# A change to a kernel

A Trainium2 kernel in raw Bass. Each change is traced through the code before it is run; then its result is given, and at the end why.

## The inputs

From the reference program:

~~~python
D_MODEL = 1024
BATCH = 1
SEQ = 512
DEPTH = 2
CHUNK = 64
N_EVEN = (DEPTH + 1) // 2
N_ODD = DEPTH // 2
LRU_WIDTH = 512
LRU_BLOCKS = 8
LRU_BLOCK = LRU_WIDTH // LRU_BLOCKS
LRU_CONV = 4
LRU_C = 8.0
SB_HEADS = 8
SB_HEAD_DIM = 64
SB_WIDTH = SB_HEADS * SB_HEAD_DIM
SB_QBLOCK = 128
EVEN_IN = 2 * LRU_WIDTH + 3 * SB_WIDTH
EVEN_MIX = LRU_WIDTH + SB_WIDTH
SW_HEADS = 16
SW_KV_HEADS = 4
SW_GROUPS = SW_HEADS // SW_KV_HEADS
SW_HEAD_DIM = 64
SW_WINDOW = 128
SW_WINDOW_CHUNKS = SW_WINDOW // CHUNK
ODD_IN = (SW_HEADS + 2 * SW_KV_HEADS) * SW_HEAD_DIM
ROPE_THETA = 10000.0
D_FF = 2816
FFN_CONV = 3
RMS_EPS = 1e-6
kernel_name = "hybrid_rglru_stickbreak_swa_convffn"
~~~

The reference program's inputs, by name, type and shape:

~~~text
x: float32 [1, 512, 1024]
positions: int32 [1, 512]
even_w_in: float32 [1, 1024, 2560]
even_conv_w: float32 [1, 4, 512]
even_conv_b: float32 [1, 512]
lru_w_a: float32 [1, 8, 64, 64]
lru_b_a: float32 [1, 8, 64]
lru_w_x: float32 [1, 8, 64, 64]
lru_b_x: float32 [1, 8, 64]
lru_lambda: float32 [1, 512]
even_w_out: float32 [1, 1024, 1024]
odd_w_qkv: float32 [1, 1024, 1536]
odd_sinks: float32 [1, 16]
odd_w_o: float32 [1, 1024, 1024]
ffn_w_up: float32 [2, 1024, 5632]
ffn_conv_w: float32 [2, 3, 5632]
ffn_conv_b: float32 [2, 5632]
ffn_w_down: float32 [2, 2816, 1024]
norm_mix_pre: float32 [2, 1024]
norm_mix_post: float32 [2, 1024]
norm_ffn_pre: float32 [2, 1024]
norm_ffn_post: float32 [2, 1024]
~~~

## The kernel

This version passes the check below. Parts that the changes do not touch are left out, as marked.

~~~python
from contextlib import ExitStack
import numpy as np
import concourse.bass as bass
from concourse import mybir
F32 = mybir.dt.float32
F32R = mybir.dt.float32r
BF16 = mybir.dt.bfloat16
I32 = mybir.dt.int32
ALU = mybir.AluOpType
ACT = mybir.ActivationFunctionType
AX = mybir.AxisListType
P = 128
T = 512
D = 1024
DT = D // P
TT = T // P
LRU = 512
LT = LRU // P
HD = 64
SB_HEADS = 8
PAIRS = SB_HEADS // 2
F = 2816
FT = F // P
CHUNK = 64
NCH = T // CHUNK
KV = 4
EPS = 1e-6
SCALE = HD ** -0.5
MASKED = -1e30
RING = 3
UK = 8
DOWN_K = [(0, 8), (8, 16), (16, FT)]
N_IN, N_OUT, N_UP, N_DOWN, N_QKV = 10, 4, FT, 4 * len(DOWN_K), 6
U_IN = 0
U_OUT = [N_IN, 0]
U_UP = [U_OUT[0] + N_OUT, 0]
U_DOWN = [U_UP[0] + N_UP, 0]
U_QKV = U_DOWN[0] + N_DOWN
# ... lines 39 to 41 left out
N_UNITS = U_DOWN[1] + N_DOWN
G_SHIFT = N_DOWN - 4
HALF = T // 2
N_BOUNDARY = 3
V_CONV = 64
V_CONVB, V_BA, V_BX, V_LAM = V_CONV + 16, V_CONV + 20, V_CONV + 24, V_CONV + 28
V_ROWS0 = V_LAM + 4
V_ROWSF = 4 * 2 * FT
def group_of(u):
    shift = 0
    for layer in range(2):
        if u >= U_DOWN[layer] + N_DOWN:
            shift += G_SHIFT
        elif u >= U_DOWN[layer]:
            return U_DOWN[layer] - shift + (u - U_DOWN[layer]) // len(DOWN_K)
    return u - shift
G_QKV = group_of(U_QKV)
G_OUT1 = group_of(U_OUT[1])
U_V = U_QKV + 2
ROPE_UNITS = [U_QKV + j for j in (0, 1, 3, 4, 5)]
U_LAST_OUT = U_OUT[1] + 3
OWN_SLOT = U_UP + [U_LAST_OUT]
SW_STEPS = 2 * KV
HALVED = {U_UP[0], U_UP[0] + 1, U_QKV, U_QKV + 1, U_UP[1], U_UP[1] + 1}
def post_squares(bi):
    return 8 * bi
def post_sums(bi):
    return (0, 9, 9 + 5)[bi]
def pre_sums(p):
    return (DT - 1) * p
def a_halves(bi):
    return (0, 3, 4)[bi]
def full_tiles(bi):
    return (0, 1, 4)[bi]
def evacuated(g):
    return g + 1 - N_IN if g < G_QKV else g + 1 - N_IN - N_QKV
def dmas_of(u):
    for layer in range(2):
        if U_UP[layer] <= u < U_DOWN[layer]:
            return 2
    return 1
def slot(u):
    if u in OWN_SLOT:
        return RING + OWN_SLOT.index(u)
    return (u - sum(u > x for x in OWN_SLOT)) % RING
def slot_before(u):
    return max((v for v in range(u) if slot(v) == slot(u)), default=-1)
def loaded_at(u):
    return 16 * sum(dmas_of(v) for v in range(2, u + 1) if slot(v) == slot(u))
def build(nc, io, out):
    es = ExitStack()
    def sem(name):
        return es.enter_context(nc.semaphore(name))
    base = (nc.sbuf_base + 31) // 32 * 32
    where = [base]
    def at(name, shape, dt, offset):
        return nc.alloc_sbuf_tensor_at(name, shape, dt, offset=offset)
    def size(shape, dt):
        n = 2 if dt == BF16 else 4
        for s in shape[1:]:
            n *= s
        return (n + 31) // 32 * 32
    def place(name, shape, dt):
        t = at(name, shape, dt, where[0])
        where[0] += size(shape, dt)
        return t
# ... lines 108 to 115 left out
    hx_hi = place("hx_hi", [P, DT, T], F32R)
    hx_lo_f32 = at("hx_lo_f32", [P, DT, T], F32, where[0])
    hx_lo = place("hx_lo", [P, DT, T], F32R)
# ... lines 119 to 151 left out
    def inbig(name, shape, dt):
        t = at(name, shape, dt, big.at_)
        big.at_ += size(shape, dt)
        assert big.at_ <= where[0], name
        return t
    SPAN = sum(T - P * j for j in range(TT))
    OFF = [0, T, 2 * T, T + (T - P)]
# ... lines 159 to 213 left out
    ps = es.enter_context(nc.psum_tensor("ps", [P, 8 * T], F32))
    def bank(b, n=1):
        return ps[:, T * b:T * (b + n)]
    OUT0_BANKS = [6, 0, 4, 2]
    def last_tokens(t):
        b0 = group_banks(group_of(U_DOWN[1] + 9))
        return bank((b0, 6, b0 + 1, 7)[t])[:, 0:256]
    def tokens_of(h):
        return slice(HALF * h, HALF * h + HALF)
    def halves(t):
        return t.rearrange("p (h c) -> p h c", h=2)
    def out_tile(u, b0, b):
        if u in HALVED:
            return bank(b0, 2).rearrange("p (h b c) -> p b h c", h=2, b=2)[:, b]
        return halves(bank(b0 + b))
    def group_banks(g):
        if g == G_QKV + N_QKV - 1:
            return 0
        if g >= G_OUT1:
            return (2, 0, 4)[(g - N_IN) % 3]
        if N_IN <= g < N_IN + N_OUT:
            return OUT0_BANKS[g - N_IN]
        return 2 * (g % 3) if g < N_IN else 2 * ((g - N_IN) % 3)
    def out_half_bank(u, h):
        return bank((6, 3)[h] if u == U_LAST_OUT else group_banks(group_of(u)) + h)
    S_BANKS, T_BANK, O_BANK = 4, 6, 7
    def half_bank(n):
        return n if n < 4 else 6 + n % 2
    def gate_bank(g):
        return bank(g % 3)
    SB_OUT = 3
    def sb_set(h):
        return 3 * (h % 2)
# ... lines 247 to 251 left out
    first_hi, first_lo, pregain_in = sem("first_hi"), sem("first_lo"), sem("pregain_in")
    w_loaded = [sem(f"w_loaded{s}") for s in range(RING + 3)]
    w_hi_done, w_lo_done, unit_done, group_evac = (sem(n) for n in (
        "w_hi_done", "w_lo_done", "unit_done", "group_evac"))
    half_mm, half_evac = sem("half_mm"), sem("half_evac")
    zeroed, consts_cast, vec_mm, vec_done, xt_mm, xt_copied = (sem(n) for n in (
        "zeroed", "consts_cast", "vec_mm", "vec_done", "xt_mm", "xt_copied"))
    hx_hi_done, hx_ready, post_t, x_new, m_first = (sem(n) for n in (
        "hx_hi_done", "hx_ready", "post_t", "x_new", "m_first"))
# ... lines 261 to 284 left out
    PHASES = [U_IN, U_OUT[0], U_UP[0], U_DOWN[0], U_QKV, U_OUT[1], U_UP[1], U_DOWN[1]]
    FFN_TAPS = V_ROWS0
    def ffn_vec(layer, what, j):
        return FFN_TAPS + V_ROWSF * layer + 2 * FT * what + j
    def gain(which, layer, i):
        c = 16 * which + 8 * layer + i
        return vec[:, c:c + 1]
    def col(c):
        return vec[:, bass.ds(c, 1)] if not isinstance(c, int) else vec[:, c:c + 1]
    def tile_(t, i):
        return t[:, bass.ds(i, 1), :].rearrange("p a t -> p (a t)") if not isinstance(i, int) else t[:, i, :]
    def sw_kw(s, c):
        return HD if s % 2 == 0 and c == 0 else P
    def by_head(t):
        return t.rearrange("p (h c) -> p h c", h=2)
    def y_tokens(t, s):
        kv, hf = s // 2, s % 2
        return t[:, 2 * kv:2 * kv + 2, HALF * hf:HALF * hf + HALF].rearrange("p g (c t) -> p g c t", t=CHUNK)
    def values_out():
        return bank(O_BANK).rearrange("p (c g t) -> p g c t", c=4, g=2)
    def split_at(layer, u):
        return {0: u + 4, 1: None, 2: None}.get(u - U_UP[layer], u + 2)
    block = es.enter_context(nc.Block())
    def first_piece(n):
        return n % 2, slice(2 * (n // 2), 2 * (n // 2) + 2)
    def piece_signal(n, early, done):
        return done if n >= 6 else early
    def piece_wait(engine, n, early, done):
        if n >= 6:
            engine.wait_ge(done, n - 5)
        else:
            engine.wait_ge(early, n + 1)
    @block.sync
    def _(sp_):
        def slot_free(u, i=None, per=0):
            if i is not None:
                sp_.wait_ge(unit_done, i * per + (u - RING + 1))
            elif slot_before(u) >= 0:
                sp_.wait_ge(unit_done, slot_before(u) + 1)
        def load(u, src, dst=None):
            s = slot(u)
            sp_.dma_start(w_raw[s][:] if dst is None else dst, src).then_inc(w_loaded[s], 16)
        def cols(w, c0, n=2 * P):
            c = slice(c0, c0 + n) if isinstance(c0, int) else bass.ds(c0, n)
            return w[:, c].rearrange("(k p) n -> p k n", p=P)
        def whole(s, k=UK):
            return w_raw[s][:, 0:k].rearrange("p k b n -> p k (b n)")
        def load_cols(u, w, c0):
            slot_free(u)
            load(u, cols(w, c0), whole(slot(u)))
# ... lines 335 to 375 left out
                def swap_halves(i):
                    for b in range(2):
                        sp_.wait_ge(rope_raw, 2 * i + b + 1)
                        for a in range(4):
                            c = a ^ 1
                            sp_.dma_start(rsw[i % 2][b][32 * a:32 * a + 32, :], rp[i % 2][b][32 * c:32 * c + 32, :]).then_inc(rope_sw[i % 2][b], 16)
# ... lines 382 to 405 left out
            def load_up(u, j, i=None):
                slot_free(u, i, RING)
                for b in range(2):
                    load(u, cols(w_up, j * P + F * b, P), w_raw[slot(u)][:, :, b, :])
# ... lines 410 to 434 left out
        def pre_norm(p):
            for i in range(1, DT):
                pool.wait_ge(sq_done, DT * p + i + 1)
                if i == 1:
                    if p:
                        pool.wait_ge(pms_mm, 2 * p)
                    ins = pool.tensor_tensor(sumsq[:], sq[0][:], sq[1][:], ALU.add)
                else:
                    pool.wait_ge(sum_done, pre_sums(p) + i - 1)
                    ins = pool.tensor_tensor(sumsq[:], sumsq[:], sq[i % 2][:], ALU.add)
                ins.then_inc(sum_done, 1)
        def whole_sums(bi, n):
            for i in range(1, n):
                pool.wait_ge(psq_done, post_squares(bi) + i + 1)
                if i == 1:
                    pool.wait_ge(ms_mm, bi + 1)
                    ins = pool.tensor_tensor(sumsq[:], sq[0][:], sq[1][:], ALU.add)
                else:
                    pool.wait_ge(psum_done, post_sums(bi) + i - 1)
                    ins = pool.tensor_tensor(sumsq[:], sumsq[:], sq[i % 3][:], ALU.add)
                ins.then_inc(psum_done, 1)
        def half_sums(bi, h):
            for j in range(2):
                q = 2 + 3 * h + j
                pool.wait_ge(psq_done, post_squares(bi) + q + 1)
                for b in range(2):
                    pool.wait_ge(psum_done, post_sums(bi) + 1 + 4 * h + 2 * j + b)
                    pool.tensor_tensor(sumsq[:, tokens_of(h)], sumsq[:, tokens_of(h)], sq[q % 3][:, tokens_of(b)], ALU.add).then_inc(psum_done, 1)
# ... lines 463 to 470 left out
        half_sums(2, 0)
        half_sums(2, 1)
        pre_norm(3)
    @block.scalar
    def _(act):
        def split_hi(u, k=UK, i=None, per=RING, cnt=0):
            s = slot(u)
            at_ = loaded_at(u)
            act.wait_ge(w_loaded[s], at_ if i is None else i * cnt + at_)
            act.activation(w_hi[s][:, 0:k], w_raw[s][:, 0:k], ACT.Copy).then_inc(w_hi_done, 1)
        def square(p, i, src):
            if i >= 2:
                act.wait_ge(sum_done, pre_sums(p) + max(1, i - 2))
            elif p:
                act.wait_ge(pms_mm, 2 * p)
            act.activation(sq[i % 2][:], src, ACT.Square).then_inc(sq_done, 1)
        def root(p):
            act.wait_ge(ms_mm, p + 1)
            act.activation(std[:], bank(7)[:, 0:TT], ACT.Sqrt, scale=1.0 / D, bias=eps).then_inc(std_done, 1)
        def post_square(bi, q, src):
            if q < 3:
                act.wait_ge(ms_mm, bi + 1)
            elif bi == 1:
                act.wait_ge(psum_done, post_sums(bi) + max(1, q - 3))
            elif q == 7:
                act.wait_ge(pms_mm, 2 * bi + 1)
            else:
                act.wait_ge(psum_done, post_sums(bi) + {3: 1, 4: 1, 5: 3, 6: 5}[q])
            act.activation(sq[q % 3][:], src, ACT.Square).then_inc(psq_done, 1)
        def post_root(bi, h):
            act.wait_ge(pms_mm, 2 * bi + h + 1)
            act.activation(std[:, 2 * h:2 * h + 2], bank(7)[:, 2 * h:2 * h + 2], ACT.Sqrt, scale=1.0 / D, bias=eps).then_inc(pstd_done, 1)
        eps = narrow[:, 9, 0:1]
        def first_split_hi(n):
            u, ks = first_piece(n)
            act.wait_ge(first_in[n], 16)
            act.activation(w_hi[u][:, ks], w_raw[u][:, ks], ACT.Copy).then_inc(piece_signal(n, first_hi, w_hi_done), 1)
        act.dma_start(vrow[0:16, 0, :], io["norm_mix_pre"].rearrange("l (i c) -> (l i) c", c=P)).then_inc(pregain_in, 16)
        act.preload_act_table_set("sqrt_and_others")
        first_split_hi(0)
        for i in range(DT):
            if i == 0:
                act.wait_ge(vec_done, 1)
            act.wait_ge(xt_copied, i + 1)
            act.activation(hx_hi[:, i, :], x[:, i, :], ACT.Identity, scale=gain(0, 0, i)).then_inc(hx_hi_done, 1)
            if i % 2 == 0:
                if i:
                    first_split_hi(i)
                first_split_hi(i + 1)
            square(0, i, x[:, i, :])
        split_hi(2)
        root(0)
        act.wait_ge(setup_v, 1)
        act.activation(narrow[:, 1, 0:LT], narrow[:, 0, 0:LT], ACT.Exp, scale=-1.0).then_inc(setup_a, 1)
        def sines():
            act.wait_ge(setup_v, 3)
            act.activation(sin_t[:], ang[:], ACT.Sin).then_inc(setup_a, 1)
            act.activation(cos_t[:], angc[:], ACT.Sin).then_inc(setup_a, 1)
        def z_of(h):
            return bank(sb_set(h), 3)[:, 0:SPAN]
        def sb_softplus(h):
            act.wait_ge(z_mm, h // 2 + 1)
            if h >= 2:
                act.wait_ge(cum_mm, h - 1)
            t = sp[h % 2]
            act.activation(t[:], z_of(h), ACT.Abs).then_inc(abs_done, 1)
            act.wait_ge(abs_done, h + 1)
            act.activation(t[:], t[:], ACT.Exp, scale=-1.0).then_inc(exp_done, 1)
            act.wait_ge(exp_done, h + 1)
            act.activation(t[:], t[:], ACT.Ln, bias=1.0).then_inc(ln_done, 1)
        def sb_hi(h):
            act.wait_ge(sp_done, h + 1)
            if h >= 2:
                act.wait_ge(av_mm, h // 2)
            act.activation(sp_hi[h % 2][:], sp[h % 2][:], ACT.Copy).then_inc(sp_hi_done, 1)
        def sb_weights(h):
            act.wait_ge(cum_mm, h + 1)
            act.activation(z_s[h % 2][:], z_of(h), ACT.Exp).then_inc(w_done, 1)
        def sb_out(p):
            act.wait_ge(av_mm, p + 1)
            act.activation(yb_hi[:, p, :], bank(SB_OUT), ACT.Copy).then_inc(yb_hi_done, 1)
        def center_tap(t):
            act.wait_ge(half_evac, 6 + t + 1)
            act.activation(xc[:, t, :], (ug, uv)[t % 2][:], ACT.Identity, scale=col(V_CONV + 12 + t),
                           bias=col(V_CONVB + t)).then_inc(xc_center, 1)
        def lru_gates():
            for t in range(LT):
                for b, (dst, bias) in enumerate(((lru_r, V_BA), (lru_i, V_BX))):
                    act.wait_ge(gate_mm, 2 * t + b + 1)
                    act.activation(dst[:, t, :], gate_bank(2 * t + b), ACT.Sigmoid, bias=col(bias + t)).then_inc(gate_act, 1)
            act.wait_ge(setup_v, 2)
            act.wait_ge(gate_act, 2 * LT)
            for t in range(LT):
                act.activation(lru_th[:, t, :], lru_r[:, t, :], ACT.Tanh, scale=plam[:, t:t + 1]).then_inc(lru_act, 1)
            act.preload_act_table_set("natural_log_exp_and_others")
        def lru_decays():
            act.wait_ge(lru_act, LT)
            for t in range(LT):
                act.activation(lru_a[:, t, :], lru_r[:, t, :], ACT.Exp, scale=nlam[:, t:t + 1]).then_inc(lru_act, 1)
        act.preload_act_table_set("natural_log_exp_and_others")
        act.wait_ge(vec_done, 2)
# ... lines 572 to 612 left out
        def whole_squares(bi, i, u):
            for b in range(2):
                if b == 0:
                    act.wait_ge(m_first, full_tiles(bi) + i + 1)
                else:
                    act.wait_ge(unit_done, u + 1)
                post_square(bi, 2 * i + b, bank(group_banks(group_of(u)) + b))
        def half_square(bi, h, j, u):
            if h == 0:
                act.wait_ge(ahalf_mm, a_halves(bi) + j + 1)
            else:
                act.wait_ge(unit_done, u + 1)
            post_square(bi, 6 + h if bi == 1 else 2 + 3 * h + j, out_half_bank(u, h))
        def half_out(bi, h, j, u):
            i = 3 if bi == 1 else 1 + j
            half_square(bi, h, j, u)
            act.activation(m[:, 2 * i:2 * i + 2, tokens_of(h)], halves(out_half_bank(u, h)),
                           ACT.Copy).then_inc(group_evac if h else ahalf_evac, 1)
        def raw(i):
            u = ROPE_UNITS[i]
            act.wait_ge(unit_done, u + 1)
            if i >= 2:
                act.wait_ge(rope_done, 2 * i)
            for b in range(2):
                act.activation(halves(rp[i % 2][b][:]), out_tile(u, group_banks(group_of(u)), b), ACT.Copy,
                               scale=SCALE if i else 1.0).then_inc(rope_raw, 1)
        def boundary(bi, which, layer, last, splits):
            def hi(h, i):
                act.wait_ge(x_new, 2 * DT * bi + DT * h + i + 1)
                act.activation(hx_hi[:, i, tokens_of(h)], x[:, i, tokens_of(h)], ACT.Identity,
                               scale=gain(which, layer, i)).then_inc(hx_hi_done, 1)
            act.preload_act_table_set("sqrt_and_others")
            for j, v in enumerate(last):
# ... lines 646 to 658 left out
            for i in range(DT):
                hi(1, i)
                square(bi + 1, i, x[:, i, :])
                if i == (3 if bi == 1 else 5):
                    split_hi(splits[2])
# ... lines 664 to 666 left out
        def out_projection(layer):
            u = U_OUT[layer]
            whole_squares(2 * layer, 0, u)
            if layer == 0:
                split_hi(u + 3)
            split_hi(u + 4)
        def ffn_up(layer, j, u, i=None):
# ... lines 674 to 676 left out
            if i is not None or j or layer:
                act.wait_ge(prod_done, f)
            act.activation(cg[:], ug[:], ACT.Identity, scale=col(ffn_vec(layer, 2, j)), bias=col(ffn_vec(layer, 3, j))).then_inc(center, 1)
            act.wait_ge(group_evac, evacuated(g) if i is None else i * RING + evacuated(g))
            if i is not None or j or layer:
                act.wait_ge(g_ready, f)
            act.activation(cv[:], uv[:], ACT.Identity, scale=col(ffn_vec(layer, 2, j + FT)), bias=col(ffn_vec(layer, 3, j + FT))).then_inc(center, 1)
            v = split_at(layer, u)
            if v is not None:
# ... lines 686 to 690 left out
        def token_squares(u, mp, b):
            if b == 0:
                act.wait_ge(mtok_mm, mp + 1)
                if mp:
                    act.wait_ge(mtok_sq, TT * mp)
            else:
                act.wait_ge(unit_done, u + 1)
            for t in (2 * b, 2 * b + 1):
                c0 = T * group_banks(group_of(u)) + 256 * t
                act.activation(sq[b][:, 256 * (t % 2):256 * (t % 2) + 256], ps[:, c0:c0 + 256], ACT.Square, accum_out=narrow[:, t, mp:mp + 1]).then_inc(mtok_sq, 1)
        def last_squares(t):
            act.wait_ge(mtok_mm, 3 + t + 1)
            if t == 0:
                act.wait_ge(mtok_sq, TT * 3)
            act.activation(sq[t // 2][:, 256 * (t % 2):256 * (t % 2) + 256], last_tokens(t), ACT.Square,
                           accum_out=narrow[:, t, 3:4]).then_inc(mtok_sq, 1)
            act.wait_ge(tok_sum, t + 1)
            act.activation(std[:, t:t + 1], narrow[:, t, 4:5], ACT.Sqrt, scale=1.0 / D, bias=eps).then_inc(tok_std, 1)
        def ffn(layer):
            for j in range(3):
# ... lines 711 to 748 left out
        for t in range(TT):
            c0 = T * group_banks(group_of(U_V)) + 256 * t
            act.activation(v1[:, t, :], ps[:, c0:c0 + 256], ACT.Identity, scale=rcol[:, t:t + 1]).then_inc(v_raw, 1)
        act.preload_act_table_set("natural_log_exp_and_others")
        split_hi(U_QKV + 5)
        raw(2)
        def sw_exp(s):
            o = 4 * (s % 2)
            act.wait_ge(negm_done, s + 1)
            if s >= 2:
                act.wait_ge(pt_mm, 2 * (s - 1))
            bk = bank(S_BANKS, 2).rearrange("p (e k) -> p e k", k=P)
            for e in range(8):
                kw = sw_kw(s, e % 4)
                act.activation(prob[s % 2][:, e, 0:kw], bk[:, e, 0:kw], ACT.Exp, bias=narrow[:, o, e:e + 1],
                               accum_out=narrow[:, o + 1, e:e + 1]).then_inc(p_done, 1)
            act.wait_ge(sinkm_done, s + 1)
            act.activation(narrow[:, o + 2, 0:8], narrow[:, o + 3, 0:8], ACT.Exp).then_inc(ex_done, 1)
        def sw_copy(s, q):
            act.wait_ge(pt_mm, 2 * s + q + 1)
            if s >= 2:
                act.wait_ge(o_mm, s - 1)
            act.activation(probT[s % 2][:, 4 * q:4 * q + 4, :], bank(T_BANK).rearrange("p (e k) -> p e k", k=P),
                           ACT.Copy).then_inc(pt_copied, 1)
        def sw_out(s):
            act.wait_ge(o_mm, s + 1)
            act.activation(y_tokens(y_hi, s), values_out(), ACT.Copy).then_inc(y_hi_done, 1)
# ... lines 776 to 787 left out
            sw_copy(s, 1)
        sw_out(SW_STEPS - 1)
        out_projection(1)
        boundary(2, 2, 1, [U_OUT[1] + j for j in (1, 2, 3)], [U_UP[1] + j for j in (1, 2, 3)])
        ffn(1)
    @block.vector
    def _(dve):
        def split_lo(u, k=UK, i=None):
            s = slot(u)
            dve.wait_ge(w_hi_done, u + 1 if i is None else i * RING + (u + 1))
            dve.tensor_tensor(w_lo[s][:, 0:k], w_raw[s][:, 0:k], w_hi[s][:, 0:k], ALU.subtract).then_inc(w_lo_done, 1)
        def inverse_rms(p):
            dve.wait_ge(std_done, p + 1)
            if p:
                dve.wait_ge(pdiag_done, 2 * p)
            dve.reciprocal(rcol[:], std[:]).then_inc(rcol_done, 1)
            dve.wait_ge(rcol_done, p + 1)
            for t in range(TT):
                ins = dve.tensor_scalar(diag[:, t, :], ident, rcol[:, t:t + 1], None, ALU.mult)
            ins.then_inc(diag_done, 1)
        def post_inverse(bi, h):
            dve.wait_ge(pstd_done, 2 * bi + h + 1)
            dve.reciprocal(rcol[:, 2 * h:2 * h + 2], std[:, 2 * h:2 * h + 2]).then_inc(prcol_done, 1)
            dve.wait_ge(prcol_done, 2 * bi + h + 1)
            for t in (2 * h, 2 * h + 1):
                ins = dve.tensor_scalar(diag[:, t, :], ident, rcol[:, t:t + 1], None, ALU.mult)
            ins.then_inc(pdiag_done, 1)
        def spread(p):
            dve.wait_ge(bc_mm, p + 1)
            dve.tensor_copy(rbc[:], bank(6 if p else 4)).then_inc(rbc_done, 1)
        dve.memset(narrow[:, 9, 0:1], EPS)
        dve.memset(warm[:], 1.0).then_inc(warm_ready, 1)
        def first_split_lo(n):
            u, ks = first_piece(n)
            piece_wait(dve, n, first_hi, w_hi_done)
            dve.tensor_tensor(w_lo[u][:, ks], w_raw[u][:, ks], w_hi[u][:, ks], ALU.subtract).then_inc(piece_signal(n, first_lo, w_lo_done), 1)
        dve.wait_ge(vec_mm, 1)
        dve.tensor_copy(vec[:, 0:16], bank(5)[:, 0:16]).then_inc(vec_done, 1)
        dve.wait_ge(vec_done, 1)
        for i in range(DT):
            dve.wait_ge(xt_mm, i + 1)
            dve.tensor_copy(x[:, i, :], bank(6 + i % 2)).then_inc(xt_copied, 1)
            if i == 0:
                first_split_lo(0)
            dve.wait_ge(hx_hi_done, i + 1)
            dve.scalar_tensor_tensor(out=hx_lo[:, i, :], in0=x[:, i, :], scalar=gain(0, 0, i), in1=hx_hi[:, i, :],
                                     op0=ALU.mult, op1=ALU.subtract).then_inc(hx_ready, 1)
            if i % 2 == 0:
                if i:
                    first_split_lo(i)
                first_split_lo(i + 1)
            if i == 1:
                dve.wait_ge(const_in, 16)
                dve.tensor_scalar(tri_r[:], tri, -1.0, None, ALU.mult)
                dve.tensor_scalar(ones_r[:], ones, -1.0, None, ALU.mult)
                dve.tensor_copy(ident_r[:], ident)
                dve.tensor_copy(mask_r[:], mask).then_inc(consts_cast, 1)
        dve.wait_ge(vec_mm, 2)
        dve.tensor_copy(vec[:, 16:V_ROWS0 + 2 * V_ROWSF], bank(5)[:, 16:V_ROWS0 + 2 * V_ROWSF]).then_inc(vec_done, 1)
        dve.wait_ge(vec_done, 2)
        lam = vec[:, V_LAM:V_LAM + LT]
        dve.scalar_tensor_tensor(out=narrow[:, 0, 0:LT], in0=lam, scalar=-1.0, in1=lam, op0=ALU.mult, op1=ALU.max).then_inc(setup_v, 1)
        split_lo(2)
        inverse_rms(0)
        spread(0)
        chain = sem("setup_chain")
        made = [0]
        def step(ins):
            made[0] += 1
            ins.then_inc(chain, 1)
            dve.wait_ge(chain, made[0])
        def rotary_angles():
            c1 = 6.28125
            c2 = float(np.float32(np.int64((2 * np.pi - c1) * 2 ** 20) / 2.0 ** 20))
            c3 = float(2 * np.pi - c1 - c2)
            magic = 12582912.0
            pi = float(np.nextafter(np.float32(np.pi), np.float32(0)))
            dve.wait_ge(pos_in, 16)
            step(dve.tensor_copy(ang[:], pos_i[:]))
            step(dve.tensor_scalar(ang[:], ang[:], inv_freq, None, ALU.mult))
            step(dve.tensor_scalar(turns[:], ang[:], float(1 / (2 * np.pi)), magic, ALU.mult, ALU.add))
            step(dve.tensor_scalar(turns[:], turns[:], -magic, None, ALU.add))
            for c in (c1, c2, c3):
                step(dve.scalar_tensor_tensor(out=ang[:], in0=turns[:], scalar=-c, in1=ang[:], op0=ALU.mult, op1=ALU.add))
            step(dve.tensor_scalar(turns[:], ang[:], float(np.pi / 2), -2 * float(np.pi), ALU.is_gt, ALU.mult))
            step(dve.scalar_tensor_tensor(out=angc[:], in0=ang[:], scalar=float(np.pi / 2), in1=turns[:], op0=ALU.add, op1=ALU.add))
            step(dve.tensor_scalar(ang[:], ang[:], pi, -pi, ALU.min, ALU.max))
            dve.tensor_scalar(angc[:], angc[:], pi, -pi, ALU.min, ALU.max).then_inc(setup_v, 1)
        def softplus_lambda():
            e, s, s2, q = (narrow[:, r, 0:LT] for r in (1, 2, 3, 4))
            dve.wait_ge(setup_a, 1)
# ... lines 879 to 890 left out
        def rotary_signs():
            dve.wait_ge(setup_a, 3)
            step(dve.tensor_scalar(sin_t[:], sin_t[:], rope_sign, None, ALU.mult))
            dve.wait_ge(sink_in, 16)
            v = sink_row[:].rearrange("p (k g h) -> p g k h", g=2, h=2)
            for g in range(2):
                step(dve.tensor_copy(sink[64 * g:64 * g + 64, :].rearrange("p (h k) -> p k h", h=2), v[64 * g:64 * g + 64, g]))
            step(dve.tensor_scalar(nsink[:], sink[:], -1.0, None, ALU.mult))
        def z_of(h):
            return bank(sb_set(h), 3)[:, 0:SPAN]
        def sb_softplus(h):
            dve.wait_ge(ln_done, h + 1)
            t = sp[h % 2]
            dve.scalar_tensor_tensor(out=t[:], in0=z_of(h), scalar=0.0, in1=t[:], op0=ALU.max, op1=ALU.add).then_inc(sp_done, 1)
        def sb_lo(h):
            dve.wait_ge(sp_hi_done, h + 1)
            dve.tensor_tensor(sp_lo[h % 2][:], sp[h % 2][:], sp_hi[h % 2][:], ALU.subtract).then_inc(sp_lo_done, 1)
        def sb_out(p):
            dve.wait_ge(yb_hi_done, p + 1)
            dve.tensor_tensor(yb_lo[:, p, :], bank(SB_OUT), yb_hi[:, p, :], ALU.subtract).then_inc(yb_ready, 1)
        def half_done(n):
            if n % 2:
                dve.wait_ge(unit_done, n // 2 + 1)
            else:
                dve.wait_ge(half_mm, n // 2 + 1)
        def evac_q(n, t):
            half_done(n)
            dve.tensor_tensor(qT[:, t, :], bank(half_bank(n)), rbc[:], ALU.mult).then_inc(half_evac, 1)
        def evac_k(n, t):
            half_done(n)
            dve.scalar_tensor_tensor(out=kT[t][:], in0=bank(half_bank(n)), scalar=SCALE, in1=rbc[:],
                                     op0=ALU.mult, op1=ALU.mult).then_inc(half_evac, 1)
        def evac_v(n, c0):
            half_done(n)
            for t in (2 * (n % 2), 2 * (n % 2) + 1):
                ins = dve.tensor_scalar(v0[:, t, c0:c0 + 256], bank(half_bank(n))[:, 256 * (t % 2):256 * (t % 2) + 256], rcol[:, t:t + 1], None, ALU.mult)
            ins.then_inc(half_evac, 1)
        def evac_xr(n, t):
            half_done(n)
            if t >= 2:
                dve.wait_ge(xc_tap, 3 * (t - 1))
            dve.tensor_tensor((ug, uv)[t % 2][:], bank(half_bank(n)), rbc[:], ALU.mult).then_inc(half_evac, 1)
        def taps(t):
            dve.wait_ge(xc_center, t + 1)
            for s in range(1, 4):
                if s > 1:
                    dve.wait_ge(xc_tap, 3 * t + s - 1)
                dve.scalar_tensor_tensor(out=xc[:, t, s:], in0=(ug, uv)[t % 2][:, 0:T - s], scalar=col(V_CONV + 4 * (3 - s) + t),
                                         in1=xc[:, t, s:], op0=ALU.mult, op1=ALU.add).then_inc(xc_tap, 1)
        def evac_gr(n, t):
            half_done(n)
            dve.tensor_tensor(gr[:, t, :], bank(half_bank(n)), rbc[:], ALU.mult).then_inc(half_evac, 1)
        def evac(n):
            u, b = n // 2, n % 2
            if u in (0, 5):
                evac_q(n, 2 * (u == 5) + b)
            elif u in (1, 6):
                evac_k(n, 2 * (u == 6) + b)
            elif u in (2, 7):
                evac_v(n, 256 * (u == 7))
            elif u in (3, 4):
                evac_xr(n, 2 * (u - 3) + b)
            else:
                evac_gr(n, 2 * (u - 8) + b)
# ... lines 955 to 1008 left out
        dve.wait_ge(ya_hi_done, 1)
        dve.tensor_tensor(ya_lo[:], xc[:], ya_hi[:], ALU.subtract).then_inc(ya_ready, 1)
        sb_out(3)
        split_lo(12)
# ... lines 1013 to 1016 left out
        def m_copy(bi, i, u):
            for b in range(2):
                dve.wait_ge(psq_done, post_squares(bi) + 2 * i + b + 1)
                ins = dve.tensor_copy(m[:, 2 * i + b, :], bank(group_banks(group_of(u)) + b))
            ins.then_inc(group_evac, 1)
        def out_projection(layer):
            u = U_OUT[layer]
            m_copy(2 * layer, 0, u)
            if layer == 0:
                split_lo(u + 3)
            split_lo(u + 4)
        def boundary(bi, post, pre, last, splits):
            def normed(h, i):
                j = i // 2 - (4 - len(last))
                if i % 2 == 0 and j >= 0:
                    if h == 0:
                        dve.wait_ge(ahalf_evac, a_halves(bi) + j + 1)
                    else:
                        dve.wait_ge(group_evac, evacuated(group_of(last[j])))
                if i:
                    dve.wait_ge(x_new, 2 * DT * bi + DT * h + i)
                dve.scalar_tensor_tensor(out=bank(6 + h)[:, HALF:T], in0=m[:, i, tokens_of(h)], scalar=gain(*post, i),
                                         in1=bank(6 + h)[:, 0:HALF], op0=ALU.mult, op1=ALU.mult).then_inc(post_t, 1)
            def add(h, i):
                dve.wait_ge(post_t, 2 * DT * bi + DT * h + i + 1)
                dve.tensor_tensor(x[:, i, tokens_of(h)], x[:, i, tokens_of(h)], bank(6 + h)[:, HALF:T], ALU.add).then_inc(x_new, 1)
            def lo(h, i):
                dve.wait_ge(hx_hi_done, DT + 2 * DT * bi + DT * h + i + 1)
                dve.scalar_tensor_tensor(out=hx_lo[:, i, tokens_of(h)], in0=x[:, i, tokens_of(h)], scalar=gain(*pre, i),
                                         in1=hx_hi[:, i, tokens_of(h)], op0=ALU.mult, op1=ALU.subtract).then_inc(hx_ready, 1)
            post_inverse(bi, 0)
            for h in range(2):
# ... lines 1049 to 1072 left out
        def ffn_up(layer, j, u, i=None):
# ... lines 1074 to 1095 left out
            dve.wait_ge(g_hi_done, f + 1)
            dve.tensor_tensor(tile_(g_lo, j), cv[:], tile_(g_hi, j), ALU.subtract).then_inc(g_ready, 1)
        def token_gains(u, mp, b):
            if mp == b == 0:
                dve.wait_ge(last_gain_in, 16)
            dve.wait_ge(mtok_sq, TT * mp + 2 * b + 2)
            ts = slice(2 * b, 2 * b + 2)
            g = last_gain[:, 256 * mp:256 * mp + 256].unsqueeze(1).broadcast_to([P, 2, 256])
            dve.tensor_tensor(m_tok[:, ts, 256 * mp:256 * mp + 256], bank(group_banks(group_of(u)) + b).rearrange("p (t c) -> p t c", t=2),
                              g, ALU.mult).then_inc(mtok_done, 1)
# ... lines 1106 to 1168 left out
        def sink_of(t, s):
            return by_head(t[:])[:, :, s // 2:s // 2 + 1].broadcast_to([P, 2, 4])
# ... lines 1171 to 1202 left out
        def sw_lo(s):
            dve.wait_ge(y_hi_done, s + 1)
            dve.tensor_tensor(y_tokens(y_lo, s), values_out(), y_tokens(y_hi, s), ALU.subtract).then_inc(y_ready, 1)
        dve.tensor_tensor(cos_t[:], cos_t[:], rbc[:], ALU.mult)
        dve.tensor_tensor(sin_t[:], sin_t[:], rbc[:], ALU.mult).then_inc(rope_tables, 1)
# ... lines 1208 to 1231 left out
    def _(pe):
        def three(dst, s_hi, s_lo, r_hi, r_lo, first, last):
            pe.matmul(dst, s_hi, r_hi, start=first, stop=False)
            pe.matmul(dst, s_hi, r_lo, start=False, stop=False)
            return pe.matmul(dst, s_lo, r_hi, start=False, stop=last)
        def unit_ready(u, i=None):
            pe.wait_ge(w_lo_done, u + 1 if i is None else i * RING + (u + 1))
        def banks_free(g, i=None):
            if i is not None:
                pe.wait_ge(group_evac, i * RING + evacuated(g - 3))
            elif g >= 3:
                q = g - G_QKV
                if 3 <= q <= 7:
                    pe.wait_ge(rope_cos, {3: 2, 4: 4, 5: 6, 6: 8, 7: 10}[q])
                elif q == 8:
                    pe.wait_ge(ex_done, SW_STEPS)
                else:
                    pe.wait_ge(group_evac, evacuated(g - 3))
        def weights(u, k, b):
            s = slot(u)
            return w_hi[s][:, k, b, :], w_lo[s][:, k, b, :]
        def columns(u, ks, src, b0, k_first=0, k_last=UK - 1, koff=0, signal_first=False, hooks=None):
            for b in range(2):
                for k in ks:
                    if hooks and (b, k) in hooks:
                        hooks[b, k]()
                    last = three(bank(b0 + b), *weights(u, k, b), src[0][:, k + koff, :], src[1][:, k + koff, :],
                                 k + koff == k_first, k + koff == k_last)
                if signal_first and b == 0:
                    last.then_inc(m_first, 1)
            return last
        def tokens(u, b0, hooks):
            s = slot(u)
            for t in range(TT):
                dst = ps[:, T * b0 + 256 * t:T * b0 + 256 * t + 256]
                tt = slice(P * t, P * t + P)
                for k in range(UK):
                    if (t, k) in hooks:
                        hooks[t, k]()
                    r = [w[s][:, k].rearrange("p b n -> p (b n)") for w in (w_hi, w_lo)]
                    last = three(dst, hx_hi[:, k, tt], hx_lo[:, k, tt], r[0], r[1], k == 0, k == UK - 1)
            return last
        hx = (hx_hi, hx_lo)
        y = (y_hi, y_lo)
        gg = (g_hi, g_lo)
        def mean_square(p):
            if p:
                pe.wait_ge(pstd_done, 2 * p)
            pe.wait_ge(sum_done, pre_sums(p + 1))
            for t in range(TT):
                last = pe.matmul(bank(7)[:, t:t + 1], sumsq[:, P * t:P * t + P], ones[:, 0:1], start=t == 0, stop=t == TT - 1)
            last.then_inc(ms_mm, 1)
        def post_mean_square(bi, h):
            if h:
                pe.wait_ge(pstd_done, 2 * bi + 1)
            else:
                pe.wait_ge(std_done, bi + 1)
            pe.wait_ge(psum_done, post_sums(bi) + (5 if bi == 1 else 5 + 4 * h))
            q = 6 + h if bi == 1 else 4 + 3 * h
            pe.wait_ge(psq_done, post_squares(bi) + q + 1)
            for t in (2 * h, 2 * h + 1):
                c = P * (t - 2 * h)
                srcs = (sumsq[:, P * t:P * t + P], sq[q % 3][:, c:c + P], sq[q % 3][:, HALF + c:HALF + c + P])
                for i, src in enumerate(srcs):
                    last = pe.matmul(bank(7)[:, t:t + 1], src, ones[:, 0:1], start=i == 0 and t == 2 * h, stop=i == 2 and t == 2 * h + 1)
            last.then_inc(pms_mm, 1)
        def post_spread(bi, h):
            pe.wait_ge(pdiag_done, 2 * bi + h + 1)
            if h:
                pe.wait_ge(pstd_done, 2 * bi + 2)
            elif bi == 2:
                pe.wait_ge(ahalf_evac, a_halves(2) + 3)
            pe.matmul(bank(6 + h)[:, 0:HALF], ones, diag[:, 2 * h:2 * h + 2, :].rearrange("p t c -> p (t c)"),
                      start=True, stop=True).then_inc(pbc_mm, 1)
        def spread(n):
            pe.wait_ge(diag_done, n + 1)
            pe.matmul(bank(6 if n else 4), ones, diag[:].rearrange("p t c -> p (t c)"), start=True, stop=True).then_inc(bc_mm, 1)
        def first_two(ready, fill):
            for k in range(UK):
                ready(k)
                if k == UK - 1:
                    fill(k)
                for u in range(2):
                    if u and k < UK - 1:
                        fill(k)
                    for b in range(2):
                        last = three(bank(half_bank(2 * u + b)), *weights(u, k, b), hx_hi[:, k, :], hx_lo[:, k, :], k == 0, k == UK - 1)
                        if k == UK - 1 and b == 0:
                            last.then_inc(half_mm, 1)
                    if k == UK - 1:
                        last.then_inc(unit_done, 1)
        def unit(u, src, i=None, hooks=None):
            g = group_of(u)
            banks_free(g, i)
            unit_ready(u, i)
            columns(u, range(UK), src, group_banks(g), signal_first=src is y, hooks=hooks).then_inc(unit_done, 1)
        def keep_warm(n):
            for _ in range(n):
                pe.matmul(bank(4)[:, 0:HALF], warm[:, 0:P], warm[:], start=True, stop=True)
        pe.wait_ge(warm_ready, 1)
        keep_warm(4)
        pe.wait_ge(ident_in, 16)
        pe.wait_ge(pregain_in, 16)
        pe.transpose(bank(5)[:, 0:16], vrow[0:16, 0, :], ident[0:16, 0:16]).then_inc(vec_mm, 1)
        def turn(i):
            pe.wait_ge(x_loaded[i // 2], 16)
            if i >= 2:
                pe.wait_ge(xt_copied, i - 1)
            for t in range(TT):
                last = pe.transpose(bank(6 + i % 2)[:, P * t:P * t + P], x_in[:, t, P * i:P * i + P], ident)
            last.then_inc(xt_mm, 1)
        def turn_vectors():
            pe.wait_ge(vec_in, 16 * 14)
            pe.wait_ge(vec_done, 1)
            c = 0
            for r, n in enumerate([V_ROWS0] + [4 * FT] * 4):
                last = pe.transpose(bank(5)[:, c:c + n], vrow[0:n, r, :], ident[0:n, 0:n])
                c += n
            last.then_inc(vec_mm, 1)
# ... lines 1351 to 1353 left out
        def fill_start(k):
            if k + 2 < DT:
                turn(k + 2)
            if k == DT - 2:
                turn_vectors()
            if k == DT - 1:
                pe.wait_ge(xt_copied, DT)
                pe.wait_ge(consts_cast, 1)
                mean_square(0)
        def start_ready(k):
            pe.wait_ge(hx_ready, k + 1)
            if k % 2 == 0:
                piece_wait(pe, k, first_lo, w_lo_done)
                piece_wait(pe, k + 1, first_lo, w_lo_done)
        first_two(start_ready, fill_start)
        spread(0)
        pe.wait_ge(vec_done, 2)
        def half(n, between=None):
            u, b = n // 2, n % 2
            dst = bank(half_bank(n))
            if n == 5:
                pe.wait_ge(std_done, 1)
# ... lines 1376 to 1378 left out
            if u in (2, 7):
                for t in (2 * b, 2 * b + 1):
                    tt = slice(P * t, P * t + P)
                    for k in range(UK):
                        r = [w[slot(u)][:, k].rearrange("p b n -> p (b n)") for w in (w_hi, w_lo)]
                        last = three(dst[:, 256 * (t % 2):256 * (t % 2) + 256], hx_hi[:, k, tt], hx_lo[:, k, tt], r[0], r[1], k == 0, k == UK - 1)
            else:
                for k in range(UK):
                    last = three(dst, *weights(u, k, b), hx_hi[:, k, :], hx_lo[:, k, :], k == 0, k == UK - 1)
                    if k == UK - 1:
                        last.then_inc(unit_done if b else half_mm, 1)
# ... lines 1390 to 1393 left out
        def sb_z(p):
# ... lines 1395 to 1399 left out
            for j in (0, 1, 3, 2):
                for e in range(2):
                    rows = slice(HD * e, HD * e + HD)
                    c0 = T * sb_set(e) + OFF[j]
                    pe.matmul(ps[:, c0:c0 + T - P * j], kT[p][rows, P * j:P * j + P], qT[rows, p, P * j:T], start=j != 3, stop=False,
                              skip_group_check=True)
            for j in range(TT):
                for e in range(2):
                    c0 = T * sb_set(e) + OFF[j]
                    last = pe.matmul(ps[:, c0:c0 + P], ident_r[:], mask_r[:], start=False, stop=False, skip_group_check=True)
            last.then_inc(z_mm, 1)
        def sb_cum(h):
            pe.wait_ge(sp_lo_done, h + 1)
            for j in range(TT):
                for jj in range(j, TT):
                    n = T - P * jj
                    c0 = T * sb_set(h) + OFF[j] + P * (jj - j)
                    for part in (sp_hi[h % 2], sp_lo[h % 2]):
                        last = pe.matmul(ps[:, c0:c0 + n], (tri_r if jj == j else ones_r)[:], part[:, OFF[jj]:OFF[jj] + n],
                                         start=False, stop=(jj == TT - 1 and part is sp_lo[h % 2]), skip_group_check=True)
            last.then_inc(cum_mm, 1)
        def sb_av(p):
            pe.wait_ge(w_done, 2 * p + 2)
            if p in (0, 2):
                pe.wait_ge(half_evac, 6 if p == 0 else 16)
            for j in range(TT):
                n = T - P * j
                for e in range(2):
                    c = HD * (2 * p + e)
                    last = pe.matmul(bank(SB_OUT)[HD * e:HD * e + HD, P * j:T], v0[:, j, c:c + HD], z_s[e][:, OFF[j]:OFF[j] + n],
                                     start=j == 0, stop=j == TT - 1, skip_group_check=True)
            last.then_inc(av_mm, 1)
        def lru_gate(g):
            t, b = g // 2, g % 2
            if g == 0:
                pe.wait_ge(gates_in, 64)
            if g >= 3:
                pe.wait_ge(gate_act, g - 2)
            pe.wait_ge(xc_tap, 3 * (t + 1))
            pe.matmul(gate_bank(g), gate_w[:, b, t, :], xc[:, t, :], start=True, stop=True).then_inc(gate_mm, 1)
        def lru_gates(k):
            for g in {2: (0, 1), 3: (2,), 4: (3,), 5: (4,), 6: (5,), 7: (6, 7)}.get(k, ()):
                lru_gate(g)
        def mixer_out(layer, k):
            if layer == 1:
                return y_hi[:, k, :], y_lo[:, k, :]
            return (ya_hi[:, k, :], ya_lo[:, k, :]) if k < LT else (yb_hi[:, k - LT, :], yb_lo[:, k - LT, :])
        def out_whole(layer, ks, first=False, end=False):
            u = U_OUT[layer]
            for k in ks:
                for b in range(2):
                    last = three(bank(group_banks(group_of(u)) + b), *weights(u, k, b), *mixer_out(layer, k),
                                 first and k == ks[0], end and k == ks[-1])
                    if end and k == ks[-1] and b == 0:
                        last.then_inc(m_first, 1)
            if end:
                last.then_inc(unit_done, 1)
        def out_half(layer, j, h, k, first, last):
            u = U_OUT[layer] + j
            hi, lo = mixer_out(layer, k)
            for b in range(2):
                dst = out_half_bank(u, h)[:, tokens_of(b)]
                ins = three(dst, *weights(u, k, b), hi[:, tokens_of(h)], lo[:, tokens_of(h)], first and b == 0, last and b == 1)
            return ins
        def down_half(u, h, k, k0):
            for b in range(2):
                dst = bank(group_banks(group_of(u)) + h)[:, tokens_of(b)]
                ins = three(dst, *weights(u, k - k0, b), g_hi[:, k, tokens_of(h)], g_lo[:, k, tokens_of(h)],
                            k == 0 and b == 0, k == FT - 1 and b == 1)
            return ins
        def first_half(u, h, k):
            for b in range(2):
                dst = bank(group_banks(group_of(u)) + h)[:, tokens_of(b)]
                ins = three(dst, *weights(u, k, b), hx_hi[:, k, tokens_of(h)], hx_lo[:, k, tokens_of(h)], k == 0 and b == 0,
                            k == UK - 1 and b == 1)
            return ins
# ... lines 1476 to 1542 left out
        def first_units(bi, u):
            a_copied, evac = a_halves(bi) + (1 if bi == 1 else 3), evacuated(group_of(u) - 1)
            pe.wait_ge(ahalf_evac, a_copied)
            for j in range(2):
                unit_ready(u + j)
                for k in range(UK):
                    if j == 0 and k == 3:
                        post_mean_square(bi, 1)
                    if j == 0 and k == 6:
                        post_spread(bi, 1)
                    pe.wait_ge(hx_ready, DT + 2 * DT * bi + k + 1)
                    first_half(u + j, 0, k)
            pe.wait_ge(group_evac, evac)
            for k in range(UK):
                pe.wait_ge(hx_ready, 2 * DT + 2 * DT * bi + k + 1)
                for j in range(2):
                    last = first_half(u + j, 1, k)
# ... lines 1560 to 1605 left out
        def last_part(t, c):
            u = U_DOWN[1] + 9 + c
            k0, k1 = DOWN_K[c]
            for k in range(k0, k1):
                r = [w[slot(u)][:, k - k0].rearrange("p b n -> p (b n)") for w in (w_hi, w_lo)]
                last = three(last_tokens(t), g_hi[:, k, P * t:P * t + P], g_lo[:, k, P * t:P * t + P], r[0], r[1], k == 0, k == FT - 1)
            return last
# ... lines 1613 to 1643 left out
        def sw_turn(s, q):
            pe.wait_ge(pn_done, 2 * s + q + 1)
            if s or q:
                pe.wait_ge(pt_copied, 2 * s + q)
            for c in range(4):
                kw = sw_kw(s, c)
                last = pe.transpose(bank(T_BANK)[0:kw, P * c:P * c + P], prob[s % 2][:, 4 * q + c, 0:kw], ident)
            last.then_inc(pt_mm, 1)
# ... lines 1652 to 1666 left out
        def out_first(ks):
            out_whole(1, ks, first=ks[0] == 0)
        def out_a(j, ks):
            for k in ks:
                last = out_half(1, j, 0, k, k == 0, k == UK - 1)
            if ks[-1] == UK - 1:
                last.then_inc(ahalf_mm, 1)
        def out_b(j, ks):
            for k in ks:
                out_half(1, j, 1, k, k == 0, False)
        def out_begin(j):
            banks_free(group_of(U_OUT[1] + j))
            unit_ready(U_OUT[1] + j)
# ... lines 1680 to 1743 left out
_INS = ["x", "positions", "even_w_in", "even_conv_w", "even_conv_b", "lru_w_a", "lru_b_a", "lru_w_x", "lru_b_x",
        "lru_lambda", "even_w_out", "odd_w_qkv", "odd_sinks", "odd_w_o", "ffn_w_up", "ffn_conv_w", "ffn_conv_b",
        "ffn_w_down", "norm_mix_pre", "norm_mix_post", "norm_ffn_pre", "norm_ffn_post"]
def _consts():
    c = np.zeros((P, 4 * P + 2), np.float32)
    s, t = np.arange(P)[:, None], np.arange(P)[None, :]
    c[:, 0:P] = s == t
    c[:, P:2 * P] = 1.0
    c[:, 2 * P:3 * P] = s >= t
    c[:, 3 * P:4 * P] = np.where(s >= t, MASKED, 0.0)
    half = HD // 2
    c[:, 4 * P] = (10000.0 ** (-np.arange(half) / half)).astype(np.float32)[np.arange(P) % half]
    c[:, 4 * P + 1] = np.where(np.arange(P) % HD < half, -1.0, 1.0)
    return c
def kernel(**inputs):
# ... lines 1759 to 1762 left out
    for name in _INS + ["consts"]:
        a = _consts() if name == "consts" else np.ascontiguousarray(inputs[name])
        arrays[f"in_{name}"] = a
        io[name] = nc.dram_tensor(f"in_{name}", a.shape, mybir.dt.from_np(a.dtype), kind="ExternalInput").ap()
    out = nc.dram_tensor("out", (1, T, D), F32, kind="ExternalOutput").ap()
# ... lines 1768 to 1771 left out
~~~

## The check

Each version is built for the chip and then run in the instruction-level simulator with its race detector on. The run must end, and the outputs must be finite and agree with the reference within bounds. A version can fail by a data race, a semaphore race, a deadlock, NaN or inf, wrong values, a read of memory that it has not written, or a refusal by the build. The simulator fills memory that was never written with NaN and refuses most reads of bytes that still belong to an earlier tile. The race detector takes semaphore waits and drains, with what follows from them, as order. Queue order serves between TensorE's matmuls and transposes, except in the row-tile case below; on another engine it does not order a compute instruction's write after an earlier compute instruction's read, whatever the distance. It also counts as data races, when nothing orders them, two engines on one PSUM bank and 32-partition quadrant, reads included; two matmuls from different row tiles of one tiling mode into one bank and quadrant; and two Pool instructions in which different Q7 cores both read or both write the same 16 partitions, the cores being counted from each operand's start partition. A wait on an engine's compute instruction covers its earlier compute instructions. Most reads of SBUF or PSUM bytes last written under another tensor's name are refused, padding included.

## Change 1, to the kernel above

~~~diff
--- before.py
+++ after.py
@@ -507,16 +507,19 @@
             act.activation(w_hi[u][:, ks], w_raw[u][:, ks], ACT.Copy).then_inc(piece_signal(n, first_hi, w_hi_done), 1)
         act.dma_start(vrow[0:16, 0, :], io["norm_mix_pre"].rearrange("l (i c) -> (l i) c", c=P)).then_inc(pregain_in, 16)
         act.preload_act_table_set("sqrt_and_others")
-        first_split_hi(0)
         for i in range(DT):
+            if i % 2 == 0:
+                first_split_hi(i)
             if i == 0:
                 act.wait_ge(vec_done, 1)
+            if i < 2:
+                act.wait_ge(xt_mm, i + 1)
+            else:
+                act.wait_ge(xt_copied, i + 1)
+            act.activation(hx_hi[:, i, :], x[:, i, :] if i >= 2 else bank(6 + i), ACT.Identity, scale=gain(0, 0, i)).then_inc(hx_hi_done, 1)
+            if i % 2 == 0:
+                first_split_hi(i + 1)
             act.wait_ge(xt_copied, i + 1)
-            act.activation(hx_hi[:, i, :], x[:, i, :], ACT.Identity, scale=gain(0, 0, i)).then_inc(hx_hi_done, 1)
-            if i % 2 == 0:
-                if i:
-                    first_split_hi(i)
-                first_split_hi(i + 1)
             square(0, i, x[:, i, :])
         split_hi(2)
         root(0)
@@ -827,16 +830,14 @@
         for i in range(DT):
             dve.wait_ge(xt_mm, i + 1)
             dve.tensor_copy(x[:, i, :], bank(6 + i % 2)).then_inc(xt_copied, 1)
-            if i == 0:
-                first_split_lo(0)
+            if i % 2 == 0:
+                first_split_lo(i)
             dve.wait_ge(hx_hi_done, i + 1)
             dve.scalar_tensor_tensor(out=hx_lo[:, i, :], in0=x[:, i, :], scalar=gain(0, 0, i), in1=hx_hi[:, i, :],
                                      op0=ALU.mult, op1=ALU.subtract).then_inc(hx_ready, 1)
             if i % 2 == 0:
-                if i:
-                    first_split_lo(i)
                 first_split_lo(i + 1)
-            if i == 1:
+            if i == 5:
                 dve.wait_ge(const_in, 16)
                 dve.tensor_scalar(tri_r[:], tri, -1.0, None, ALU.mult)
                 dve.tensor_scalar(ones_r[:], ones, -1.0, None, ALU.mult)
@@ -1306,8 +1307,28 @@
         def spread(n):
             pe.wait_ge(diag_done, n + 1)
             pe.matmul(bank(6 if n else 4), ones, diag[:].rearrange("p t c -> p (t c)"), start=True, stop=True).then_inc(bc_mm, 1)
+        def first_step(fill):
+            pe.wait_ge(hx_hi_done, 1)
+            for u in range(2):
+                piece_wait(pe, u, first_hi, w_hi_done)
+                for b in range(2):
+                    pe.matmul(bank(half_bank(2 * u + b)), weights(u, 0, b)[0], hx_hi[:, 0, :], start=True, stop=False)
+                if u == 0:
+                    piece_wait(pe, 0, first_lo, w_lo_done)
+                    for b in range(2):
+                        pe.matmul(bank(half_bank(b)), weights(0, 0, b)[1], hx_hi[:, 0, :], start=False, stop=False)
+            pe.wait_ge(hx_ready, 1)
+            fill(0)
+            for b in range(2):
+                pe.matmul(bank(half_bank(b)), weights(0, 0, b)[0], hx_lo[:, 0, :], start=False, stop=False)
+            for b in range(2):
+                pe.matmul(bank(half_bank(2 + b)), weights(1, 0, b)[0], hx_lo[:, 0, :], start=False, stop=False)
+            piece_wait(pe, 1, first_lo, w_lo_done)
+            for b in range(2):
+                pe.matmul(bank(half_bank(2 + b)), weights(1, 0, b)[1], hx_hi[:, 0, :], start=False, stop=False)
         def first_two(ready, fill):
-            for k in range(UK):
+            first_step(fill)
+            for k in range(1, UK):
                 ready(k)
                 if k == UK - 1:
                     fill(k)
~~~

### Trace

**Step 1. The hunks.**
- ACT start loop: `first_split_hi(0)` moves inside the loop. `hx_hi[:, i, :]` for i = 0, 1 is now made from `bank(6 + i)` after `xt_mm`, not from `x` after `xt_copied`. The `xt_copied` wait now stands before `square`, and the even pieces are split before the activation.
- DVE start loop: `first_split_lo(i)` for even i moves between the copy and the `hx_lo` instruction. The constant casts move from i == 1 to i == 5.
- PE: new `first_step(fill)` does k = 0 for units 0 and 1 in banks 0 to 3, with waits on `hx_hi_done`, `first_hi`, `first_lo` and `hx_ready`. `first_two` now loops from k = 1.

**Step 2. Does the new wait order stall?**
ACT i = 0: `first_in[0]`, `vec_done` 1, `xt_mm` 1, activation (`hx_hi_done` = 1), piece 1, then `xt_copied` 1 and the square.
DVE i = 0: `xt_mm` 1, copy (`xt_copied` = 1), piece 0 low after `first_hi` 1, `hx_hi_done` 1, `hx_lo` (`hx_ready` = 1), piece 1 low after `first_hi` 2.
PE: `hx_hi_done` 1, `first_hi` 1, `first_lo` 1, `first_hi` 2, `hx_ready` 1, `fill(0)`, `first_lo` 2. Each value is raised by an instruction that does not sit behind the PE wait.
`turn(0)` and `turn(1)` must stand in the left-out lines around 1351, since `fill_start(k)` starts at `turn(2)`. Their printed consumers wait for `xt_mm` 1 and 2.
For i = 2, ACT waits `xt_copied` 3, which needs `turn(2)`. That is issued by `fill(0)` after `hx_ready` 1, so there is no circle.
For a middle trip, k = 4, PE waits `hx_ready` 5 and pieces 4 and 5. DVE makes piece 4 before `hx_lo` 4 and piece 5 after it, and needs nothing from PE step 4.
For the last trip, pieces 6 and 7 use `w_hi_done` and `w_lo_done` at 1 and 2. `fill(7)` waits `consts_cast`, raised by DVE at i == 5. No deadlock appears in the printed lines.

**Step 3. Are the k = 0 products complete?**
Unit 0 gets hi·hi, lo·hi and hi·lo. Unit 1 gets hi·hi, hi·lo and lo·hi. Each of banks 0 to 3 has one `start=True` over 512 columns, then only `start=False` until k = 7. Step k = 1 uses pieces 0 and 1, as `first_piece` gives slice 0:2, and both low pieces were waited for. Values and accumulation bits close.

**Step 4. Can `turn(2)` overwrite bank 6 under the new ACT read?**
`turn(2)` waits only `xt_copied` 1, which no longer implies that ACT is done with bank 6. In `first_step`, however, `pe.wait_ge(hx_hi_done, 1)` comes first, and that is raised by this ACT read. `turn(3)` into bank 7 follows `start_ready(1)`, which waits `hx_ready` 2; DVE raises it after waiting `hx_hi_done` 2. Both overwrites are ordered.

**Step 5. Two readers of bank 6.**
ACT i = 0 runs `act.wait_ge(xt_mm, i + 1)` and then an activation with input `bank(6 + i)`, bank 6, all 128 partitions.
DVE i = 0 runs `dve.wait_ge(xt_mm, i + 1)` and then `dve.tensor_copy(x[:, i, :], bank(6 + i % 2))`, also bank 6, all quadrants.
Does anything order these two reads? Before its activation, ACT waits `first_in[0]`, `vec_done` 1 and `xt_mm` 1. `vec_done` 1 comes from the DVE copy of `vec[:, 0:16]`, which precedes the tensor copy and does not cover it. The `xt_copied` 1 wait comes after the activation in ACT order.
In the other direction, DVE waits `vec_done` 1 and `xt_mm` 1 before its copy. `hx_hi_done` 1 is awaited only after the copy. Neither read is ordered before the other.
The Trainium skill's PSUM page states that ScalarE and VectorE on one bank and quadrant collide even when both only read, with a hardware error and mostly wrong data. The check counts this as a data race. In timing, both engines are released by the same `xt_mm` increment, so actual overlap is likely too.

**Step 6. The same for i = 1, bank 7.**
ACT has waited `xt_copied` 1, then `xt_mm` 2, and reads bank 7. DVE waits `xt_mm` 2 and reads bank 7. DVE's `hx_hi_done` 1 wait covers only ACT's first activation. The pair is again unordered. From i = 2 ACT reads `x` after `xt_copied`, so no further pair arises.

**Step 7. What else did the moved `xt_copied` wait carry?**
`hx_lo` for i = 0 reads `x[:, 0, :]`, which DVE's copy wrote. Before the change, DVE's `hx_hi_done` 1 implied ACT's `xt_copied` 1, hence the copy's completion. Now `hx_hi_done` 1 implies only `xt_mm` 1. DVE itself never waits `xt_copied`, and `first_split_lo(0)` between them waits `first_hi` 1, raised by ACT before any `xt_copied` wait.
The skill's VectorE page says the DRAIN does not make a same-engine read-after-write safe, though one intervening DVE op removed the staleness measured there. At i = 0 such an op exists; at i = 1 there is none between the copy and the `hx_lo` read, since the split is only for even i. The i = 1 read has no semaphore order after its write: `hx_hi_done` 2 rests on ACT's `xt_mm` 2 and `xt_copied` 1. This is a second unordered access, also class B.

**Step 8. Operands and remaining moves.**
An fp32 PSUM read by ACT with a `[P, 1]` scale and an F32R output in SBUF is legal. `x` holds a copy of the same values, so `hx_lo` would be numerically right. The later casts are still ahead of `consts_cast` in `fill(7)`. `square(0, i, x[:, i, :])` still follows `xt_copied`.

**Step 9. Forecast.**
The first fault met is the unordered pair of ACT and DVE reads of bank 6, released by the same semaphore value. It is repeated on bank 7, and the missing order inside DVE on `x` ranks behind it. No deadlock, wrong accumulation or illegal operand was found ahead of it. A data race report is expected.

Verdict before the run: it fails with a data race (chance of passing: 3 in 100).

### Result

The version failed with a data race.

~~~text
PsumBankConflict: PSUM bank conflict (core 0): Activation READ(ps) and the earlier DVE READ(ps) both use PSUM bank 6, partitions 0-31, and nothing orders them: the earlier instruction is DVE instruction #4 and engine Activation is only synchronized with DVE instructions through #3.
Prior Instruction I-1960 : DVE TensorCopy wait:S[xt_mm]>=1 out=[dt.float32@x_58_set:[[4096, 128], [1, 512]]] in=[dt.float32@ps_set+3072:[[4096, 128], [1, 512]]]  update:S[xt_copied]++1
Current Instruction I-666 : ACT Activation wait:S[xt_mm]>=1 out=[dt.float32r@hx_hi_60_set:[[4096, 128], [1, 512]]] in=[dt.float32@ps_set+3072:[[4096, 128], [1, 512]], 0, dt.float32@vec_65_set:[[448, 128], [1, 1]], 0] func=ActivationFunctionType.Identity  update:S[hx_hi_done]++1
~~~

## Trying a fix

Steps 5 and 6: the message's ACT Activation (I-666) and DVE TensorCopy (I-1960) both wait `xt_mm` >= 1 and read bank 6; bank 7 repeats it. Keeping ACT's early read requires DVE's copy to follow it. Step 7's missing order on `x` needs an `xt_copied` wait.

~~~diff
--- before.py
+++ after.py
@@ -830,8 +830,10 @@
         for i in range(DT):
             dve.wait_ge(xt_mm, i + 1)
+            if i < 2:
+                dve.wait_ge(hx_hi_done, i + 1)
             dve.tensor_copy(x[:, i, :], bank(6 + i % 2)).then_inc(xt_copied, 1)
             if i % 2 == 0:
                 first_split_lo(i)
-            dve.wait_ge(hx_hi_done, i + 1)
+            dve.wait_ge(xt_copied if i < 2 else hx_hi_done, i + 1)
             dve.scalar_tensor_tensor(out=hx_lo[:, i, :], in0=x[:, i, :], scalar=gain(0, 0, i), in1=hx_hi[:, i, :],
                                      op0=ALU.mult, op1=ALU.subtract).then_inc(hx_ready, 1)
~~~

For i = 0 and 1 the copy follows ACT's read, and `hx_lo` follows the completed copy. From i = 2 `hx_hi_done` still carries `xt_copied`. No circle forms: ACT's first activation needs only `vec_done` 1 and `xt_mm` 1 from other compute engines, and its second needs only `xt_copied` 1 and `xt_mm` 2 besides. The remaining risk is a fault in left-out lines or one hidden behind the early report; the printed `first_step` waits close. Chance of passing: 90 in 100.

The patched version passed the check.

The run confirms that the patched order passes the check, but not on a chip, where it was not run. The patch cures the bank 6 and bank 7 pairs and gives up the overlap of ACT's two PSUM reads with DVE's copies. ACT's early reads, `first_step` and the moved casts stay. The `xt_copied` wait before `hx_lo` was not tested alone, so the run does not prove that it was needed.

## Why change 1 failed

The deciding rule is on the PSUM page of the Trainium skill: two engines on one bank and quadrant collide, reads against reads included. Before the change ACT read `x` after `xt_copied`, so it did not touch banks 6 and 7 in this loop, and its wait also tied DVE's `hx_lo` to the finished copy. A chip would be harmed, with status 1004 and mostly wrong data when the reads overlap; one increment releases both, so overlap is likely (not run).

The trace in hindsight. Step 5 decided it: it named the bank 6 pair and showed that `vec_done` 1 does not cover the copy, exactly as the message counts.

The message settles bank 6. The bank 7 pair of step 6 follows from the same code, but no run reported it. Nor did a run report the unordered read of `x` in step 7; its counts hold, since `hx_hi_done` 2 rests on `xt_copied` 1 and `xt_mm` 2. The patched version has neither: both copies follow ACT's reads, `hx_lo` for i = 0, 1 follows `xt_copied` i + 1, and from i = 2 `hx_hi_done` still implies `xt_copied` i + 1.

Step 2 placed `turn(0)` and `turn(1)` in left-out lines.

To carry over. When a change lets ScalarE read a PSUM bank directly instead of VectorE's SBUF copy, check that its read is ordered against every VectorE access, reads included, to the same bank and quadrant, and check which later VectorE reads of the copy had relied on the wait that was dropped.
